# A change to a kernel

A Trainium2 kernel in raw Bass. Each change is traced through the code before it is run; then its result is given, and at the end why.

## The inputs

From the reference program:

~~~python
D_MODEL = 1024
BATCH = 1
SEQ = 512
DEPTH = 1
CHUNK = 64
Q_BLOCK = 128
MIX_WIDTH = D_MODEL
POOL_WIDTH = MIX_WIDTH // 2
POOL_WINDOWS = (2, 4, 8, 16)
POOL_GROUPS = len(POOL_WINDOWS)
POOL_GROUP_DIM = POOL_WIDTH // POOL_GROUPS
ATTN_WIDTH = MIX_WIDTH - POOL_WIDTH
DIFF_HEAD_DIM = 64
V_HEAD_DIM = 2 * DIFF_HEAD_DIM
N_DIFF_HEADS = ATTN_WIDTH // V_HEAD_DIM
IN_WIDTH = POOL_WIDTH + 3 * ATTN_WIDTH
D_FF = 2816
CONV_WIDTH = 3
ROPE_THETA = 10000.0
EPS = 1e-6
PLE_DIM = 256
ATT_HEADS = 8
ATT_HEAD_DIM = 64
KV_LATENT = 128
IDX_HEADS = 8
IDX_HEAD_DIM = 64
TOPK_MAX = 256
ATT_SCALE = ATT_HEAD_DIM ** -0.5
IDX_W_SCALE = (IDX_HEADS ** -0.5) * (IDX_HEAD_DIM ** -0.5)
REL_BUCKETS = 32
REL_MAX_DIST = 128
HG_HEADS = 4
HG_KEY_DIM = 128
HG_VAL_DIM = 128
ATT_WIDTH = ATT_HEADS * ATT_HEAD_DIM
IDX_Q_WIDTH = IDX_HEADS * IDX_HEAD_DIM
HG_KW = HG_HEADS * HG_KEY_DIM
HG_VW = HG_HEADS * HG_VAL_DIM
N_IN = sum(IN_SPLITS)
_drawn_inputs = setup_inputs
def setup_inputs(seed=0):
    out = dict(first_inputs(seed))
    for name, value in second_inputs(seed + 1).items():
        if name != "x":
            out[name + "_2"] = value
    return out
def setup_inputs(seed=0):
    import zlib
    import numpy as np
    out = dict(_drawn_inputs(seed))
    spreads = {}
    factors = {'lambda_k2': 6.949,
     'conv_b': 2.762,
     'rel_bias_2': 4.572,
     'kv_norm_g_2': 3.614,
     'kidx_norm_g_2': 3.128,
     'b_gate_2': 8.0,
     'ffn2_pre_g_2': 2.889,
     'ffn2_post_g_2': 4.305,
     'ple_pre_g_2': 18.262,
     'hgrn_lb_2': 3.087,
     'hgrn_norm_g_2': 4.877,
     'ple_post_g_2': 3.143}
    for name, (base, spread) in spreads.items():
        noise = np.random.default_rng([zlib.crc32(name.encode()), seed]).standard_normal(out[name].shape)
        drawn = base * np.exp(spread * noise) if base else spread * noise
        out[name] = __import__('jax').numpy.asarray(drawn.astype(out[name].dtype))
    for name, factor in factors.items():
        out[name] = (out[name] * factor).astype(out[name].dtype)
    return out
~~~

## The kernel

This version passes the check below. Parts that the changes do not touch are left out, as marked.

~~~python
from contextlib import ExitStack
import numpy as np
import concourse.bass as bass
from concourse import mybir
F32 = mybir.dt.float32
F32R = mybir.dt.float32r
BF16 = mybir.dt.bfloat16
I32 = mybir.dt.int32
ALU = mybir.AluOpType
ACT = mybir.ActivationFunctionType
AX_X = mybir.AxisListType.X
P = 128
T = 512
D = 1024
DC = D // P
FF = 2816
FC = FF // P
QB = T // P
EPS = 1e-6
HEADS = 4
DSA_HEADS = 8
DIFF_SCALE = 64 ** -0.5
# ... lines 23 to 38 left out
PARAMS = {}
# ... lines 40 to 46 left out
    PARAMS[_name] = (_at, _n)
    _at += _n
N_PARAMS = _at
# ... lines 50 to 59 left out
UNIT = {}
_at = 0
for _name, _n, _c in STAGES:
    UNIT[_name] = (_at, _n, _c)
# ... lines 64 to 67 left out
def spread(first_tile, end_tile, rates):
    steps, at, end = [], first_tile * DC, end_tile * DC
    for rate in rates:
        pieces, left = [], min(rate, end - at)
        while left:
            n = min(left, DC - at % DC)
            pieces.append((at // DC, at % DC, at % DC + n))
            at, left = at + n, left - n
        steps.append(pieces)
    assert at == end, (at, end)
    return steps
# ... lines 79 to 102 left out
_tiles("down1", 0, DC)
_tiles("up2", 0, AUX_BANKS, AUX_BANKS, BANKS)
_tiles("up2", AUX_BANKS, 2 * FC)
# ... lines 106 to 142 left out
IDX_STEPS = [(i, h) for i in (3, 2, 1) for h in range(DSA_HEADS)]
AFTER2 = {n: [] for n in range(len(TILES2))}
AFTER2[3].append(("stat", "ckv"))
AFTER2[4].append(("spread", "ckv"))
AFTER2[5] += [("stat", "kidx"), ("wturn", 0)]
AFTER2[6] += [("spread", "kidx"), ("ckvtok", 0)]
for _t in range(4):
    AFTER2[8 + _t] += [("qlat", 2 * _t), ("qlat", 2 * _t + 1)]
# ... lines 151 to 157 stand in the diff
            _aux(*_ev)
for _a in range(DSA_STEPS + 4):
    if _a < DSA_STEPS:
        _aux("logit", _a)
# ... lines 162 to 169 left out
STAT = {n: i for i, n in enumerate(
    ["norm1"] + [f"head{h}" for h in range(4)] + ["norm2", "final1", "pre1", "post1", "mixpre", "ckv", "kidx"]
    + [f"hgrn{h}" for h in range(4)] + ["postmix", "pre2", "post2", "plepre", "plepost"])}
SUM = {n: i for i, n in enumerate(n for n in (m.replace("head0", "head").replace("hgrn0", "hgrn") for m in STAT)
# ... lines 174 to 179 stand in the diff
                  ("pre2", 8), ("p", 2), ("plepre", 8)):
    SPLIT[_name] = _at
    _at += _n
def bucket(dist):
# ... lines 184 to 218 left out
def two_blocks(nc, ins, spill, bias_rows, out):
    with ExitStack() as ctx:
# ... lines 221 to 240 left out
        a_hi = keep("a_hi", [P, DC, T], F32R)
        y_at = keep.at[0]
        a_lo = keep("a_lo", [P, DC, T], F32R)
# ... lines 244 to 247 left out
        par = keep("par", [P, N_PARAMS])
        ident = keep("ident", [P, P])
        ones = keep("ones", [P, P])
        sum_sq = keep("sum_sq", [P, T])
        sq = keep("sq", [P, 2, T])
        chunk = keep("chunk", [P, 2, T])
        root = keep("root", [P, 4 * QB])
        inverse = keep("inverse", [P, 4 * QB])
        diagonal = keep("diagonal", [P, T])
        rstd = keep("rstd", [P, T])
        rstd_mix = keep("rstd_mix", [P, T])
        gate = keep("gate", [P, T])
        val = keep("val", [P, T])
        silu = keep("silu", [P, T])
        small = keep("small", [P, 64])
        lam_in = keep("lam_in", [P, 4, 64])
        y = placer(y_at, room_at)("y", [P, DC, T])
# ... lines 265 to 270 stand in the diff
        count = r1("count", [P, 4, PAD])
        cos = r1("cos", [P, T])
        sin = r1("sin", [P, T])
        q1 = r1("q1", [P, HEADS, T])
# ... lines 275 to 312 left out
        score = [tri] + [r2(f"score{i}", [P, (i + 1) * P]) for i in range(1, QB)]
# ... lines 314 to 345 left out
        bank = [ctx.enter_context(nc.psum_tensor(f"bank{i}", [P, T], F32)) for i in range(8)]
        stat_bank = bank[7]
# ... lines 348 to 353 left out
        def tile_read(stage, i):
            return tile_sem(stage, i), TILE[stage, i][1] + 1
# ... lines 356 to 363 left out
        def prm(name, i=0, rows=P):
            return par[0:rows, PARAMS[name][0] + i:PARAMS[name][0] + i + 1]
        def sem(name):
            return ctx.enter_context(nc.semaphore(name))
# ... lines 368 to 375 left out
        total_ready = sem("total_ready")
        root_ready = sem("root_ready")
        head_summed = sem("head_summed")
        diagonal_ready = sem("diagonal_ready")
        spread_ready = sem("spread_ready")
# ... lines 381 to 386 stand in the diff
        act_ready = sem("act_ready")
        x_ready = sem("x_ready")
        y_ready = sem("y_ready")
        x_loaded = [sem(f"x_loaded{k}") for k in range(DC)]
# ... lines 391 to 438 left out
        def _(sp):
            def load_unit(src, u, slot, size):
                sp.dma_start(raw[:, slot, 0:size], src).then_inc(raw_loaded[slot], 16)
            def load_stage(name):
                first, n, blocks = UNIT[name]
                src = ins["w_" + name]
# ... lines 445 to 483 left out
        def _(pool):
            def split_unit(u, size, it=0, per_loop=0):
                slot, half = u % SLOTS, u % SLOTS
                hi, lo, src = w_hi[:, half, 0:size], w_lo[:, half, 0:size], raw[:, slot, 0:size]
                pool.wait_ge(unit_high, u + 1 + it * per_loop)
                pool.tensor_tensor(lo, src, hi.bitcast(F32), ALU.subtract).then_inc(unit_split, 1)
# ... lines 490 to 502 left out
            def make_diff(e):
# ... lines 504 to 509 left out
                src = run[:, h % 2, max(0, l - 6), :].rearrange("p (n c) -> p n c", c=2 * b)
# ... lines 511 to 522 left out
            for a in range(DSA_STEPS + 4):
                if a < DSA_STEPS:
# ... lines 525 to 533 left out
                    pool.tensor_tensor(bias_mask[a % 2][:, 0:end], t_bias[:, h % 2, first_col:first_col + end],
                                       score[i][:, :], ALU.add).then_inc(bias_mask_ready, 1)
# ... lines 536 to 543 left out
        def _(pe):
            mm = nc.tensor.matmul
            def wait(pair):
                pe.wait_ge(pair[0], pair[1])
# ... lines 548 to 569 left out
            def fill(stage, pieces):
                for t, c0, c1 in pieces:
                    u, dst = UNIT[stage][0] + t, tile_bank(stage, t)
                    if c0 == 0:
                        wait_bank(stage, t)
                        pe.wait_ge(unit_split, u + 1)
                    for c in range(c0, c1):
                        cols = slice(c * P, (c + 1) * P)
                        wh, wl = w_hi[:, u % SLOTS, cols], w_lo[:, u % SLOTS, cols]
                        mm(dst[:, :], wh, a_hi[:, c, :], start=(c == 0), stop=False)
                        mm(dst[:, :], wh, a_lo[:, c, :], start=False, stop=False)
                        step = mm(dst[:, :], wl, a_hi[:, c, :], start=False, stop=(c == DC - 1))
                    if c1 == DC:
                        step.then_inc(unit_done, 1)
            def aux_wait(*name):
                n = AUX[name]
                if n >= AUX_BANKS:
                    pe.wait_ge(aux_free[n % AUX_BANKS], n // AUX_BANKS)
                return bank[BANKS + n % AUX_BANKS]
            def sum_columns(source, column=0):
                for j in range(QB):
                    step = mm(stat_bank[:, column + j:column + j + 1], source[:, j * P:(j + 1) * P], ones[:, 0:1],
                              start=True, stop=True)
                return step
            def stat_bank_free(name):
# ... lines 595 to 601 stand in the diff
                pe.wait_ge(head_sq, h + {"head": 1, "hgrn": 7}[group])
                if h == 0:
                    stat_bank_free(group + "0")
                sum_columns(sq[:, h % 2, :], QB * h).then_inc(total_ready if h == HEADS - 1 else head_summed, 1)
            def spread(name):
                pe.wait_ge(diagonal_ready, STAT[name] + 1)
                stat_bank_free(name)
                mm(stat_bank[:, :], ones[:, :], diagonal[:, :], start=True, stop=True).then_inc(spread_ready, 1)
            def total_x(name):
                sum_x(name)
                spread(name)
            def first_three(stage, split, hi=a_hi, lo=a_lo, spread_after=()):
                first = UNIT[stage][0]
                for i in range(3):
                    wait_bank(stage, i)
                pe.wait_ge(unit_split, first + 3)
                for k in range(DC):
                    pe.wait_ge(act_ready, SPLIT[split] + k + 1)
                    for i in range(3):
                        dst, cols = tile_bank(stage, i), slice(k * P, (k + 1) * P)
                        wh, wl = w_hi[:, (first + i) % SLOTS, cols], w_lo[:, (first + i) % SLOTS, cols]
                        mm(dst[:, :], wh, hi[:, k, :], start=(k == 0), stop=False)
                        mm(dst[:, :], wh, lo[:, k, :], start=False, stop=False)
                        step = mm(dst[:, :], wl, hi[:, k, :], start=False, stop=(k == DC - 1))
                        if k == DC - 1:
                            step.then_inc(unit_done, 1)
                    if spread_after and k == 0:
                        sum_head("head", HEADS - 1)
                    if k in spread_after:
                        spread(f"head{spread_after.index(k)}")
            def first_tiles(stage, split, summed=False):
                if summed:
                    sum_x(split)
                first_three(stage, split)
                if not summed:
                    sum_x(split)
# ... lines 638 to 648 stand in the diff
                        unit_blocks(first + j, blocks, tile_bank(stage, j), 0, a_hi, a_lo, True, True, it, 4)
            def down(stage, turn):
                first = UNIT[stage][0]
                with pe.Fori(0, DC // 4) as it:
                    for at, i in enumerate(DOWN_ORDER):
# ... lines 654 to 656 left out
                        if j == 0:
                            pe.wait_ge(hidden_ready, FC * turn + (half + 1) * DOWN_CHUNKS)
                        unit_blocks(first + at, DOWN_CHUNKS, tile_bank(stage, j),
                                    half * DOWN_CHUNKS, h_hi, h_lo, half == 0, half == 1, it, 8)
            def aux1(t):
                name = aux_of_tile1(t)
                dst = aux_wait(*name)
                wait(tile_read("proj1", t))
# ... lines 665 to 674 left out
            sum_x("norm1")
            for a in range(ATT_STEPS + 2):
                if a == 0:
                    fill("proj1", [(3, 0, 4)])
                    spread("norm1")
                    fill("proj1", [(3, 4, 7)])
                    for t in range(LEAD1):
                        aux1(t)
                if a < ATT_STEPS:
# ... lines 684 to 693 stand in the diff
                    fill("proj1", FILL1[a])
                    for t in AUX1[a]:
                        aux1(t)
                if 1 <= a <= ATT_STEPS:
                    dst = aux_wait("turn", a - 1)
# ... lines 699 to 703 left out
                if a < 2:
                    dst = aux_wait("bias", a)
# ... lines 706 to 723 left out
                if a == ATT_STEPS:
                    for g in range(len(WINDOWS)):
                        dst = aux_wait("pool", g)
                        pe.wait_ge(pool_ready, g + 1)
                        mm(dst[:, :], pool_w[:, g, :], pool_d[:, g, :], start=True, stop=True).then_inc(aux_ready, 1)
            first_three("wo", "mix1", spread_after=(1, 2, 3, 4))
            for i in range(3, DC):
# ... lines 731 to 737 stand in the diff
            pe.wait_ge(const2_loaded, 16 * 3)
            for i in range(AUX_BANKS):
                wait(tile_read("up2", i))
            for n in range(LEAD2):
                if n == 0:
                    first_tiles("proj2", "mixpre")
                if n > 3:
                    project("proj2", n)
                for kind, m in AFTER2[n]:
                    if kind == "stat":
                        pe.wait_ge(head_sq, 5 + (m == "kidx"))
                        stat_bank_free(m)
                        sum_columns(sq[:, int(m == "kidx"), :]).then_inc(total_ready, 1)
                    elif kind == "spread":
                        spread(m)
                    elif kind == "wturn":
                        dst = aux_wait(kind, m)
                        wait(tile_read("proj2", 2))
# ... lines 756 to 759 left out
                    elif kind == "ckvtok":
                        dst = aux_wait(kind, m)
# ... lines 762 to 765 left out
                    elif kind == "qlat":
                        dst = aux_wait(kind, m)
                        wait(tile_read("proj2", 7 + m // 2))
# ... lines 769 to 771 left out
                    elif kind == "vturn":
                        dst = aux_wait(kind, m)
                        wait(tile_read("proj2", 11 + m))
# ... lines 775 to 778 left out
                    else:
                        dst = aux_wait(kind, m)
                        i, h = IDX_STEPS[m]
                        pe.wait_ge(norm_ready, 2)
                        wait(tile_read("proj2", 3 + h // 2))
# ... lines 784 to 786 left out
            for a in range(DSA_STEPS + 4):
                if a < DSA_STEPS:
                    h, i = a // QB, a % QB
                    end = (i + 1) * P
                    dst = aux_wait("logit", a)
# ... lines 792 to 794 left out
                if 2 <= a < DSA_STEPS + 2:
                    b = a - 2
                    dst = aux_wait("turn2", b)
# ... lines 798 to 888 left out
            for i in range(DC):
# ... lines 890 to 892 left out
                if i == 0:
                    pe.wait_ge(act_ready, SPLIT["p"] + 2)
# ... lines 895 to 907 left out
        def _(act):
            fn = nc.scalar.activation
            def wait(pair):
                act.wait_ge(pair[0], pair[1])
            def unit_high_part(u, it=0, per_loop=0):
                if u >= LAST_UNIT:
                    return
                slot, size = u % SLOTS, BLOCKS_OF[u] * P
                act.wait_ge(raw_loaded[slot], 16 * (u // SLOTS + 1) + it * (16 * per_loop // SLOTS))
                fn(w_hi[:, slot, 0:size], raw[:, slot, 0:size], ACT.Copy).then_inc(unit_high, 1)
            def units_done(v, it=0, per_loop=0):
                act.wait_ge(unit_done, v + it * per_loop)
                if v + 2 not in EARLY:
                    unit_high_part(v + 2, it, per_loop)
            def tile_finished(stage, i):
                first = UNIT[stage][0]
                if not stage.startswith("down"):
                    units_done(first + i + 1)
                    return
                group = first + 8 * (i // 4)
                if i % 4 == 0:
                    for n in range(4):
                        units_done(group + n + 1)
                units_done(group + 5 + i % 4)
            def last_tile_finished(stage):
# ... lines 933 to 944 stand in the diff
                    root_ready, 1)
            def square_head(group, h, src):
                if h >= 2:
                    act.wait_ge(head_summed, h - 1 + (3 if group == "hgrn" else 0))
                fn(sq[:, h % 2, :], src[:, h, :], ACT.Square).then_inc(head_sq, 1)
            def high(c, dst):
                act.wait_ge(chunk_ready, c + 1)
                fn(dst, chunk[:, c % 2, :], ACT.Copy).then_inc(hi_ready, 1)
            def scaled_high(g, k):
                fn(a_hi[:, k, :], x[:, k, :], ACT.Copy, scale=prm(g, k)).then_inc(hi_ready, 1)
            def scaled_highs(stage, g, before, units):
                for k in range(DC):
                    act.wait_ge(x_ready, before + k + 1)
                    scaled_high(g, k)
                    square(stage, k, x[:, k, :], (x_ready, before + k + 1))
                    if k == 3:
                        unit_high_part(UNIT[units][0] + 3)
                take_root(stage, D)
                for n in range(2):
                    units_done(UNIT[units][0] + n + 1)
# ... lines 965 to 967 left out
            def keep_branch(stage, square_stage):
                for k in range(DC):
# ... lines 970 to 974 left out
                    fn(y[:, k, :], tile_bank(stage, k)[:, :], ACT.Copy).then_inc(tile_sem(stage, k), 1)
            for dst, name in ((rot[:, :], "c_rot"), (pool_w[:, :, :], "pool_w"), (count[:, :, :], "c_count"),
                              (onehot[:, :], "c_onehot"), (rel[:, :], "rel")):
                src = ins[name].rearrange("p (g c) -> p g c", g=4) if name == "c_count" else ins[name]
                act.dma_start(dst, src).then_inc(const1_loaded, 16)
# ... lines 980 to 998 left out
            def keep_tile1(t):
# ... lines 1000 to 1006 left out
                fn(unrot[:, r % 2, :], tile_bank("proj1", t)[:, :], ACT.Copy).then_inc(tile_sem("proj1", t), 1)
# ... lines 1008 to 1015 left out
            for a in range(ATT_STEPS + 2):
                if a < ATT_STEPS:
# ... lines 1018 to 1023 left out
                    for n in range(2):
                        act.wait_ge(neg_max, 2 * a + n + 1)
                        s = 2 * (a % 2) + n
                        fn(prob[:, a % 2, n, 0:end], aux_bank("score", a, n)[:, 0:end], ACT.Exp,
                           bias=small[:, 8 + s:9 + s], scale=DIFF_SCALE,
                           accum_out=small[:, 12 + s:13 + s]).then_inc(aux_sem("score", a, n), 1)
# ... lines 1030 to 1034 left out
                if 1 <= a <= ATT_STEPS:
                    act.wait_ge(aux_ready, AUX["turn", a - 1] + 1)
                    n = ((a - 1) % QB + 1) * P
                    fn(attn_t[:, (a - 1) % 2, 0:n], aux_bank("turn", a - 1)[:, 0:n], ACT.Copy).then_inc(
                        aux_sem("turn", a - 1), 1)
                if a < 2:
                    act.wait_ge(aux_ready, AUX["bias", a] + 1)
                    cols = slice(0, T) if a == 0 else slice(T, BIAS_COLS)
                    fn(bias_slot[:, cols], aux_bank("bias", a)[0:DSA_HEADS, 0:cols.stop - cols.start],
                       ACT.Copy).then_inc(aux_sem("bias", a), 1)
                if a == 1:
                    wait(aux_read("bias", 0))
                    wait(aux_read("bias", 1))
                    act.dma_start(bias_rows, bias_slot[:, :].rearrange("h (o c) -> h o c", o=1).broadcast_to(
                        [DSA_HEADS, P, BIAS_COLS])).then_inc(bias_out, 16)
                if a >= 2 and (a - 2) % QB == QB - 1:
                    h = (a - 2) // QB
                    act.wait_ge(head_ready, h + 1)
                    fn(o1[:, h, :], tile_bank("attn", h)[:, :], ACT.Copy).then_inc(tile_sem("attn", h), 1)
                    wait(tile_read("attn", h))
                    if h == 0:
                        act.wait_ge(sum_added, DC)
# ... lines 1057 to 1072 left out
            def silu_pairs(i, it=0, per_loop=0):
                first = UNIT["up1"][0]
                for j in (i, i + 1):
                    units_done(first + 2 * j + 1, it, 2 * per_loop)
                    units_done(first + 2 * j + 2, it, 2 * per_loop)
# ... lines 1078 to 1080 left out
            with act.Fori(0, FC // 2 - 2) as it:
                silu_pairs(2, it, 2)
            silu_pairs(FC - 2)
            for k in range(DC):
                if k == DC - 1:
# ... lines 1086 to 1094 stand in the diff
                def one(i, it=0, per_loop=0):
                    if i:
                        units_done(first + 2 * i + 1, it, 2 * per_loop)
                    act.wait_ge(tile_sem(stage, 2 * i), TILE[stage, 2 * i][1] + 1 + it * (2 * per_loop // BANKS))
                    fn(slots[i % 2][:, :], slots[i % 2][:, :], ACT.Silu).then_inc(silu_ready, 1)
                    if i:
                        units_done(first + 2 * i + 2, it, 2 * per_loop)
# ... lines 1102 to 1114 left out
            def load_bias(h):
                src = bias_rows[h]
# ... lines 1117 to 1124 left out
            fn(small[:, 36:40], small[:, 32:36], ACT.Sigmoid).then_inc(lam_exp, 1)
            def keep_gate(n):
# ... lines 1127 to 1129 left out
                fn(spill_slot[s % 2][:, :], tile_bank("proj2", n)[:, :], ACT.Copy).then_inc(tile_sem("proj2", n), 1)
                wait(tile_read("proj2", n))
                act.dma_start(spill[s], spill_slot[s % 2][:, :]).then_inc(spill_out[s % 2], 16)
            for n, name in enumerate(TILES2[:LEAD2]):
# ... lines 1134 to 1139 left out
                if kind in ("ckv", "kidx"):
                    wait(tile_read("proj2", n))
                    fn(sq[:, n, :], (ckv_raw, kidx_raw)[n][:, :], ACT.Square).then_inc(head_sq, 1)
                elif kind in SPILLED:
                    s = SPILLED[kind] + t
                    wait(tile_read("proj2", n))
# ... lines 1146 to 1170 left out
            for a in range(DSA_STEPS + 4):
# ... lines 1172 to 1177 left out
                if a < DSA_STEPS:
# ... lines 1179 to 1183 left out
                    fn(prob2[:, a % 2, 0:end], logit[:, a % 2, 0:end], ACT.Exp,
                       bias=small[:, 24 + a % 2:25 + a % 2],
# ... lines 1186 to 1221 left out
            for h in range(HEADS):
                for l, b in enumerate(LEVELS):
# ... lines 1224 to 1242 left out
                    if l >= 8:
                        for m in (7, 8):
# ... lines 1245 to 1247 left out
                            src = aux_bank("pair", h, m)
# ... lines 1249 to 1318 left out
        def _(dve):
            v = nc.vector
            steps = [0]
            def step(ins_, it=0, per_loop=0):
                steps[0] += 1
                ins_.then_inc(dve_step, 1)
                dve.wait_ge(dve_step, steps[0] + (it * per_loop if per_loop else 0))
            def wait(pair):
                dve.wait_ge(pair[0], pair[1])
            def invert(name, columns=QB):
                dve.wait_ge(root_ready, SUM[name] + 1)
                step(v.reciprocal(inverse[:, 0:columns], root[:, 0:columns]))
            def make_diagonal(column=0):
                v.tensor_tensor(diagonal[:, :].rearrange("p (j t) -> p j t", j=QB),
                                ident[:, :].rearrange("p (o t) -> p o t", o=1).broadcast_to([P, QB, P]),
                                inverse[:, column:column + QB].rearrange("p (j o) -> p j o", o=1).broadcast_to(
                                    [P, QB, P]), ALU.mult).then_inc(diagonal_ready, 1)
            def take_rstd(name, dst=rstd):
                n = STAT[name]
                dve.wait_ge(spread_ready, n + 1)
                v.tensor_copy(dst[:, :], stat_bank[:, :]).then_inc(rstd_ready, 1)
                dve.wait_ge(rstd_ready, n + 1)
            def norm_heads(group, src, g, before):
                invert(group, HEADS * QB)
                make_diagonal()
                for h in range(HEADS):
# ... lines 1345 to 1351 left out
                    if h:
                        dve.wait_ge(chunk_ready, c)
                    v.scalar_tensor_tensor(chunk[:, c % 2, :], src[:, h, :], g(h), rstd[:, :], ALU.mult,
                                           ALU.mult).then_inc(chunk_ready, 1)
                    made(c)
                low(before + HEADS - 1, a_lo[:, 3 + HEADS, :], a_hi[:, 3 + HEADS, :])
            def rsqrt(name):
                invert(name)
                make_diagonal()
                take_rstd(name)
            def low(c, dst, hi):
                dve.wait_ge(hi_ready, c + 1)
                v.tensor_tensor(dst, chunk[:, c % 2, :], hi.bitcast(F32), ALU.subtract).then_inc(act_ready, 1)
            def made(c):
                dve.wait_ge(chunk_ready, c + 1)
            def slot_free(c):
                if c >= 2:
                    dve.wait_ge(act_ready, c - 1)
            def split_unit(u, it=0, per_loop=0):
                slot, size = u % SLOTS, BLOCKS_OF[u] * P
                dve.wait_ge(unit_high, u + 1 + it * per_loop)
                v.tensor_tensor(w_lo[:, slot, 0:size], raw[:, slot, 0:size], w_hi[:, slot, 0:size].bitcast(F32),
                                ALU.subtract).then_inc(unit_split, 1)
            def scaled_low(stage, g, k):
                dve.wait_ge(hi_ready, SPLIT[stage] + k + 1)
                v.scalar_tensor_tensor(a_lo[:, k, :], x[:, k, :], prm(g, k), a_hi[:, k, :].bitcast(F32), ALU.mult,
                                       ALU.subtract).then_inc(act_ready, 1)
            def scaled_done(stage, units):
                dve.sem_inc(chunk_ready, DC)
                split_unit(UNIT[units][0] + 3)
                invert(stage)
                make_diagonal()
                if units.startswith("up"):
                    split_unit(UNIT[units][0] + 4)
                take_rstd(stage)
            def norm_to_split(name, stage, g):
                rsqrt(name)
                c0 = SPLIT[stage]
                for k in range(DC + 1):
                    if k < DC:
                        slot_free(c0 + k)
                        v.scalar_tensor_tensor(chunk[:, (c0 + k) % 2, :], x[:, k, :], prm(g, k), rstd[:, :],
                                               ALU.mult, ALU.mult).then_inc(chunk_ready, 1)
                    if k:
# ... lines 1396 to 1408 stand in the diff
                        split_unit(UNIT[stage][0] + 2 * k + n)
            def splits_after(stage, k):
                u = UNIT[stage][0]
                if stage.startswith("down"):
                    if k < DC - 2:
                        split_unit(u + 8 * (k // 4) + 7 + k % 4)
                elif 0 < k < DC - 1:
                    split_unit(u + k + 3)
            def late_splits(stage, k):
                u = UNIT[stage][0]
                if stage.startswith("down") and k == DC - 2:
                    split_unit(u + 2 * DC + 1)
# ... lines 1421 to 1434 stand in the diff
                for k in range(DC + 1):
                    if k < DC:
                        if last_read is not None:
                            wait(last_read(k))
                        if k >= 2:
                            dve.wait_ge(signal, before + k - 1)
                        step(v.scalar_tensor_tensor(chunk[:, k % 2, :], src[:, k, :], prm(g, k), rstd[:, :],
                                                    ALU.mult, ALU.mult))
                        v.tensor_tensor(x[:, k, :], x[:, k, :], chunk[:, k % 2, :], ALU.add).then_inc(signal, 1)
                    if k and square_stage:
                        add_square(square_stage, k - 1)
                    if k and split:
                        scaled_low(split[0], split[1], k - 1)
                        add_square(split[0], k - 1)
# ... lines 1449 to 1451 left out
            v.memset(neg_row[:, 64:P], 0.0)
            step(v.memset(one_row[:, :], 1.0))
            dve.wait_ge(par_loaded, 16)
            for k in range(DC):
# ... lines 1456 to 1461 stand in the diff
            dve.wait_ge(const1_loaded, 16 * 7)
            step(v.tensor_copy(angle[:, :], pos_i[:, :]))
            step(v.tensor_scalar(angle[:, :], angle[:, :], prm("inv_freq"), None, ALU.mult))
            step(v.tensor_scalar(turns[:, :], angle[:, :], float(1 / (2 * np.pi)), ROUND, ALU.mult, ALU.add))
            step(v.tensor_scalar(turns[:, :], turns[:, :], ROUND, None, ALU.subtract))
            for part in TURN_PARTS:
                step(v.scalar_tensor_tensor(angle[:, :], turns[:, :], -part, angle[:, :], ALU.mult, ALU.add))
            v.tensor_scalar(sin[:, :], angle[:, :], PI_BELOW, -PI_BELOW, ALU.min, ALU.max).then_inc(trig_in, 1)
            step(v.scalar_tensor_tensor(cos[:, :], angle[:, :], -1.0, angle[:, :], ALU.mult, ALU.max))
            v.tensor_scalar(cos[:, :], cos[:, :], -1.0, float(np.pi / 2), ALU.mult, ALU.add).then_inc(trig_in, 1)
            step(v.tensor_tensor(lam_in[:, 0:3:2, :], lam_in[:, 0:3:2, :], lam_in[:, 1:4:2, :], ALU.mult))
            v.tensor_reduce(small[:, 1:3], lam_in[:, 0:3:2, :], AX_X, ALU.add).then_inc(lam_sum, 1)
            lb = PARAMS["hgrn_lb0"][0]
            v.tensor_tensor(small[:, 32:36], par[:, lb:lb + 4], par[:, lb + 4:lb + 8], ALU.subtract).then_inc(
# ... lines 1476 to 1479 left out
            v.tensor_tensor(cos[:, :], cos[:, :], rstd[:, :], ALU.mult).then_inc(cos_scaled, 1)
            v.tensor_tensor(sin[:, :], sin[:, :], rstd[:, :], ALU.mult).then_inc(cos_scaled, 1)
            dve.wait_ge(cos_scaled, 2)
            def take_tile1(t):
# ... lines 1484 to 1493 left out
                v.tensor_tensor(dst, tile_bank("proj1", t)[:, :], rstd[:, :], ALU.mult).then_inc(
                    tile_sem("proj1", t), 1)
            def rotate(t):
# ... lines 1497 to 1499 left out
                wait(tile_read("proj1", t))
# ... lines 1501 to 1507 left out
                v.tensor_tensor(dst, dst, rope_a[:, :], ALU.add).then_inc(rope_done, 1)
                dve.wait_ge(rope_done, r + 1)
            def pool_difference(t):
                g = TILES1[t][1]
                w = WINDOWS[g]
                wait(tile_read("proj1", t))
                token = pool_in[:, g % 2, PAD:]
                src, shift, n = pool_in[:, g % 2, :], 1, 0
                while shift < w:
                    to = pool_s[:, n % 2, :]
                    step(v.tensor_tensor(to[:, PAD:], src[:, PAD:], src[:, PAD - shift:PAD + T - shift], ALU.add))
                    src, shift, n = to, 2 * shift, n + 1
# ... lines 1520 to 1522 left out
                v.tensor_tensor(diff_[:, 0:w], rope_a[:, 0:w], token[:, 0:w], ALU.subtract).then_inc(pool_ready, 1)
# ... lines 1524 to 1536 left out
                        step(v.tensor_reduce(small[:, 6:7], aux_bank("score", a, n)[:, 0:end], AX_X, ALU.max))
# ... lines 1538 to 1565 left out
            for g in range(4):
# ... lines 1567 to 1571 left out
                dve.sem_inc(aux_sem("pool", g), 1)
                dve.sem_inc(chunk_ready, 1)
# ... lines 1574 to 1586 left out
            def conv_pairs(turn, it=0, skip=0):
# ... lines 1588 to 1590 left out
                for j in range(2):
                    for n, dst in ((0, gate), (1, val)):
# ... lines 1593 to 1595 left out
                        v.tensor_tensor(b[:, :], tile_bank("up1", tile)[:, :], rstd[:, :], ALU.mult).then_inc(
# ... lines 1597 to 1606 left out
                        if n == 0:
                            dve.sem_inc(gate_ready, 1)
# ... lines 1609 to 1611 left out
                    v.tensor_scalar(hidden_at(h_hi, it, at), val[:, :], 1.0, None, ALU.mult).then_inc(high_done, 1)
                    dve.wait_ge(high_done, it * 2 + (at + 1))
                    v.tensor_tensor(hidden_at(h_lo, it, at), val[:, :], hidden_at(h_hi, it, at).bitcast(F32),
                                    ALU.subtract).then_inc(hidden_ready, 1)
                    dve.wait_ge(hidden_ready, it * 2 + (at + 1))
            conv_pairs(0, skip=2)
            at_loop = steps[0]
            with dve.Fori(0, FC // 2 - 2) as it:
                conv_pairs(1, it)
# ... lines 1621 to 1640 stand in the diff
                        n = FC * turn + 2 * at + j + 1
                        dve.wait_ge(unit_done, u0 + 2 * j + 1 + it * 4)
                        v.tensor_tensor(slots[j][:, :], bank[g][:, :], rstd[:, :], ALU.mult).then_inc(bank_free[g], 1)
                        if 2 * j >= skip:
                            split_unit(u0 + 2 * j + 3, it, 4)
                        dve.wait_ge(unit_done, u0 + 2 * j + 2 + it * 4)
                        v.tensor_tensor(val[:, :], bank[u][:, :], rstd[:, :], ALU.mult).then_inc(bank_free[u], 1)
                        dve.wait_ge(bank_free[u], u_uses + 1 + it)
                        dve.wait_ge(silu_ready, n + it * 2)
                        step(v.tensor_tensor(val[:, :], slots[j][:, :], val[:, :], ALU.mult), it, 2)
                        v.tensor_scalar(hidden_at(h_hi, it, 2 * at + j), val[:, :], 1.0, None, ALU.mult).then_inc(
                            high_done, 1)
                        dve.wait_ge(high_done, n + it * 2)
                        v.tensor_tensor(hidden_at(h_lo, it, 2 * at + j), val[:, :],
                                        hidden_at(h_hi, it, 2 * at + j).bitcast(F32), ALU.subtract).then_inc(
                            hidden_ready, 1)
# ... lines 1657 to 1667 stand in the diff
                    wait(tile_done(stage, k))
                    splits_after(stage, k)
                    add_square(square_stage, k)
                    late_splits(stage, k)
            hiddens("up2", 1)
            branch_kept("down2", "post1")
            add_branch("post1", "ffn1_post_g", y, lambda k: tile_read("down2", k), x_ready, DC,
                       split=("mixpre", "mix_pre_g"))
            dve.sem_inc(chunk_ready, DC)
# ... lines 1677 to 1680 left out
            def take_tile2(n):
# ... lines 1682 to 1700 left out
                v.tensor_tensor(dst, tile_bank("proj2", n)[:, :], rstd_mix[:, :], ALU.mult).then_inc(
                    tile_sem("proj2", n), 1)
            def norm_keys(name):
                n, src, dst, g = {"ckv": (0, ckv_raw, ckv, "kv_norm_g"),
                                  "kidx": (1, kidx_raw, kidx, "kidx_norm_g")}[name]
                rsqrt(name)
                wait(tile_read("proj2", n))
                v.scalar_tensor_tensor(dst[:, :], src[:, :], prm(g), rstd[:, :], ALU.mult, ALU.mult).then_inc(
# ... lines 1709 to 1713 left out
            def selected(i):
                v.tensor_scalar(score[i][:, :], score[i][:, :], -2e38, NEG, ALU.is_gt, ALU.mult).then_inc(
                    selected_ready, 1)
                dve.wait_ge(selected_ready, QB - i)
            def index_step(s):
                i, h = IDX_STEPS[s]
                w = (i + 1) * P
                wait(aux_read("idx", s))
# ... lines 1722 to 1724 left out
                else:
                    v.scalar_tensor_tensor(score[i][:, :], relu[:, s % 2, 0:w], widx[:, i, h:h + 1],
                                           score[i][:, :], ALU.mult, ALU.add).then_inc(relu_used, 1)
# ... lines 1728 to 1891 left out
            add_branch("postmix", "mix_post_g", y, lambda k: tile_read("out", k), x_ready, 2 * DC,
                       split=("pre2", "ffn2_pre_g"))
# ... lines 1894 to 1905 left out
            add_branch("post2", "ffn2_post_g", y, lambda k: tile_read("down3", k), x_ready, 3 * DC,
                       split=("plepre", "ple_pre_g"))
# ... lines 1908 to 1936 left out
def _layout(i):
    w2 = i["w_in_2"][0]
    at = {}
# ... lines 1940 to 1942 left out
        at[name] = pos
# ... lines 1944 to 1973 left out
    par = {
# ... lines 1975 to 1999 left out
def kernel(**inputs):
# ... lines 2001 to 2004 left out
    ins = {name: nc.dram_tensor(f"in_{name}", a.shape, mybir.dt.from_np(a.dtype), kind="ExternalInput").ap()
           for name, a in arrays.items()}
    spill = nc.dram_tensor("spill", (28, P, T), F32, kind="Internal").ap()
    bias_rows = nc.dram_tensor("bias_rows", (DSA_HEADS, P, BIAS_COLS), F32, kind="Internal").ap()
# ... lines 2009 to 2012 left out
~~~

## The check

Each version is built for the chip and then run in the instruction-level simulator with its race detector on. The run must end, and the outputs must be finite and agree with the reference within bounds. A version can fail by a data race, a semaphore race, a deadlock, NaN or inf, wrong values, a read of memory that it has not written, or a refusal by the build. The simulator fills memory that was never written with NaN and refuses most reads of bytes that still belong to an earlier tile.

## Change 1, to the kernel above

~~~diff
--- before.py
+++ after.py
@@ -151,7 +151,7 @@
     AFTER2[12 + _t].append(("vturn", _t))
 _room = TILES2.index("gate0") - 1 - 7
 for _s in range(len(IDX_STEPS)):
-    AFTER2[7 + _s * _room // (len(IDX_STEPS) - 1)].append(("idx", _s))
+    AFTER2[7 + _s // 2 * _room // (len(IDX_STEPS) // 2 - 1)].append(("idx", _s))
 for _n in AFTER2:
     for _ev in AFTER2[_n]:
         if _ev[0] not in ("stat", "spread"):
@@ -174,6 +174,10 @@
                                   if n.rstrip("123") == n or n.rstrip("123") not in ("head", "hgrn"))}
 SQUARE = {n: 8 * i for i, n in enumerate(
     ["norm1", "norm2", "final1", "pre1", "post1", "mixpre", "postmix", "pre2", "post2", "plepre", "plepost"])}
+def square_at(stage, k):
+    if stage in ("final1", "pre1"):
+        return SQUARE["final1"] + 2 * k + (stage == "pre1")
+    return SQUARE[stage] + k
 SPLIT = {}
 _at = 0
 for _name, _n in (("norm1", 8), ("mix1", 8), ("norm2", 8), ("pre1", 8), ("mixpre", 8), ("y", 8), ("merged", 8),
@@ -265,6 +269,9 @@
         spill_slot = [gate, val]
         logf = silu
         bias_mask = [sum_sq, diagonal]
+        sums = {"pre1": val}
+        both_g = small[:, 48:56]
+        folded = small[:, 56:60]
         r1 = placer(room_at, room_end)
         rot = r1("rot", [P, P])
         pool_w = r1("pool_w", [P, 4, P])
@@ -381,6 +388,7 @@
         rstd_ready = sem("rstd_ready")
         sq_ready = sem("sq_ready")
         sum_added = sem("sum_added")
+        folded_ready = sem("folded_ready")
         head_sq = sem("head_sq")
         chunk_ready = sem("chunk_ready")
         hi_ready = sem("hi_ready")
@@ -595,7 +603,7 @@
                 if STAT[name]:
                     pe.wait_ge(rstd_ready, STAT[name])
             def sum_x(name):
-                pe.wait_ge(sum_added, SQUARE[name] + DC)
+                pe.wait_ge(sum_added, square_at(name, DC - 1) + 1)
                 stat_bank_free(name)
                 sum_columns(sum_sq).then_inc(total_ready, 1)
             def sum_head(group, h):
@@ -638,11 +646,23 @@
                 fill(stage, [(3, 0, 4)])
                 spread(split)
                 fill(stage, [(3, 4, DC)])
+            def folded_tiles(stage):
+                first_three(stage, "pre1")
+                sum_x("final1")
+                pe.wait_ge(sum_added, square_at("pre1", DC - 1) + 1)
+                sum_columns(sums["pre1"], QB).then_inc(total_ready, 1)
+                fill(stage, [(3, 0, 3)])
+                spread("final1")
+                fill(stage, [(3, 3, DC)])
+                spread("pre1")
             def hidden(stage, split, aux_before, summed=False):
                 first, n, blocks = UNIT[stage]
                 for b in range(AUX_BANKS):
                     pe.wait_ge(aux_free[b], (aux_before - b + AUX_BANKS - 1) // AUX_BANKS)
-                first_tiles(stage, split, summed)
+                if split == "pre1":
+                    folded_tiles(stage)
+                else:
+                    first_tiles(stage, split, summed)
                 with pe.Fori(0, n // 4 - 1) as it:
                     for j in range(4, 8):
                         wait_bank(stage, j, it)
@@ -684,10 +704,11 @@
                     h, i = a // QB, a % QB
                     end = (i + 1) * P
                     pe.wait_ge(rope_done, 2 * h + 2)
-                    for n in range(2):
-                        dst = aux_wait("score", a, n)
+                    scores = [aux_wait("score", a, n) for n in range(2)]
+                    for n, dst in enumerate(scores):
                         rows = slice(64 * n, 64 * n + 64)
                         mm(dst[:, 0:end], q1[rows, h, i * P:end], k1[rows, h, 0:end], start=True, stop=False)
+                    for dst in scores:
                         mm(dst[:, end - 64:end], neg_row[0:1, :], one_row[0:1, :], start=False,
                            stop=True).then_inc(aux_ready, 1)
                 if 0 < a < ATT_STEPS:
@@ -731,7 +752,6 @@
                 project("wo", i)
             hidden("up1", "norm2", AUX["pool", len(WINDOWS) - 1] + 1, summed=True)
             down("down1", 0)
-            total_x("final1")
             hidden("up2", "pre1", AUX["pool", len(WINDOWS) - 1] + 1)
             down("down2", 1)
             total_x("post1")
@@ -933,12 +953,12 @@
                 v = UNIT[stage][0] + UNIT[stage][1]
                 unit_high_part(v + 2)
                 act.wait_ge(unit_done, v)
-            def square(stage, k, src, made):
-                q = SQUARE[stage] + k
+            def square(stage, k, src, made, scale=1.0):
+                q = square_at(stage, k)
                 wait(made)
                 if q >= 2:
                     act.wait_ge(sum_added, q - 1)
-                fn(sq[:, q % 2, :], src, ACT.Square).then_inc(sq_ready, 1)
+                fn(sq[:, q % 2, :], src, ACT.Square, scale=scale).then_inc(sq_ready, 1)
             def take_root(name, width, columns=QB):
                 act.wait_ge(total_ready, SUM[name] + 1)
                 fn(root[:, 0:columns], stat_bank[:, 0:columns], ACT.Sqrt, bias=prm("eps"), scale=1.0 / width).then_inc(
@@ -1086,9 +1106,17 @@
                     last_tile_finished("down1")
                 else:
                     tile_finished("down1", k)
+                wait(tile_read("down1", k))
+                fn(a_hi[:, k, :], x[:, k, :], ACT.Copy, scale=both_g[:, k:k + 1]).then_inc(hi_ready, 1)
                 square("final1", k, x[:, k, :], tile_read("down1", k))
+                square("pre1", k, x[:, k, :], tile_read("down1", k), prm("norm_final_g", k))
+            unit_high_part(UNIT["up2"][0] + 3)
+            act.wait_ge(total_ready, SUM["pre1"] + 1)
             take_root("final1", D)
-            scaled_highs("pre1", "ffn1_pre_g", 0, "up2")
+            act.wait_ge(folded_ready, 1)
+            fn(root[:, 0:QB], folded, ACT.Sqrt, bias=prm("eps"), scale=1.0 / D).then_inc(root_ready, 1)
+            for n in range(2):
+                units_done(UNIT["up2"][0] + n + 1)
             def silus(stage, turn):
                 first = UNIT[stage][0]
                 slots = [gate, silu]
@@ -1396,13 +1424,14 @@
                         made(c0 + k - 1)
                         low(c0 + k - 1, a_lo[:, k - 1, :], a_hi[:, k - 1, :])
             def add_square(stage, k):
-                q = SQUARE[stage] + k
+                q = square_at(stage, k)
+                total = sums[stage] if stage in sums else sum_sq
                 dve.wait_ge(sq_ready, q + 1)
                 if k == 0:
-                    v.tensor_copy(sum_sq[:, :], sq[:, q % 2, :]).then_inc(sum_added, 1)
+                    v.tensor_copy(total[:, :], sq[:, q % 2, :]).then_inc(sum_added, 1)
                 else:
                     dve.wait_ge(sum_added, q)
-                    v.tensor_tensor(sum_sq[:, :], sum_sq[:, :], sq[:, q % 2, :], ALU.add).then_inc(sum_added, 1)
+                    v.tensor_tensor(total[:, :], total[:, :], sq[:, q % 2, :], ALU.add).then_inc(sum_added, 1)
             def splits_before(stage, k):
                 if stage.startswith("down") and k % 4 == 0:
                     for n in range(3, 7):
@@ -1421,14 +1450,21 @@
                     split_unit(u + 2 * DC + 2)
                 if not stage.startswith("down") and k == DC - 1:
                     split_unit(u + DC + 2)
-            def add_tiles(stage, square_stage):
+            def add_tiles(stage, square_stage, folded_to=None):
                 for k in range(DC):
                     splits_before(stage, k)
                     wait(tile_done(stage, k))
                     v.tensor_tensor(x[:, k, :], x[:, k, :], tile_bank(stage, k)[:, :], ALU.add).then_inc(
                         tile_sem(stage, k), 1)
                     splits_after(stage, k)
+                    if folded_to:
+                        dve.wait_ge(hi_ready, SPLIT[folded_to] + k + 1)
+                        v.scalar_tensor_tensor(a_lo[:, k, :], x[:, k, :], both_g[:, k:k + 1],
+                                               a_hi[:, k, :].bitcast(F32), ALU.mult, ALU.subtract).then_inc(
+                            act_ready, 1)
                     add_square(square_stage, k)
+                    if folded_to:
+                        add_square(folded_to, k)
                     late_splits(stage, k)
             def add_branch(name, g, src, last_read, signal, before, square_stage=None, split=None):
                 rsqrt(name)
@@ -1456,6 +1492,8 @@
                 scaled_low("norm1", "norm_mix_g", k)
                 add_square("norm1", k)
             dve.sem_inc(chunk_ready, DC)
+            final, pre = PARAMS["norm_final_g"][0], PARAMS["ffn1_pre_g"][0]
+            step(v.tensor_tensor(both_g, par[:, final:final + DC], par[:, pre:pre + DC], ALU.mult))
             for name, factor in (("attn_norm_g", 1.0 - LAM_INIT), ("ffn1_post_g", 0.5), ("ffn2_post_g", 0.5)):
                 first, n = PARAMS[name]
                 step(v.tensor_scalar(par[:, first:first + n], par[:, first:first + n], factor, None, ALU.mult))
@@ -1621,20 +1659,30 @@
             assert steps[0] - at_loop == per
             steps[0] += per * (FC // 2 - 3)
             conv_pairs(FC // 2 - 1)
-            add_tiles("down1", "final1")
-            rsqrt("final1")
-            for k in range(DC + 1):
-                if k < DC:
-                    v.scalar_tensor_tensor(x[:, k, :], x[:, k, :], prm("norm_final_g", k), rstd[:, :], ALU.mult,
-                                           ALU.mult).then_inc(x_ready, 1)
-                if k:
-                    scaled_low("pre1", "ffn1_pre_g", k - 1)
-                    add_square("pre1", k - 1)
-            scaled_done("pre1", "up2")
+            add_tiles("down1", "final1", "pre1")
+            dve.sem_inc(chunk_ready, DC)
+            split_unit(UNIT["up2"][0] + 3)
+            invert("final1")
+            pre_sum = stat_bank[:, QB:2 * QB]
+            dve.wait_ge(total_ready, SUM["pre1"] + 1)
+            step(v.tensor_tensor(folded, pre_sum, inverse[:, 0:QB], ALU.mult))
+            v.tensor_tensor(folded, folded, inverse[:, 0:QB], ALU.mult).then_inc(folded_ready, 1)
+            dve.wait_ge(folded_ready, 1)
+            make_diagonal()
+            take_rstd("final1", rstd_mix)
+            dve.wait_ge(root_ready, SUM["pre1"] + 1)
+            step(v.reciprocal(inverse[:, QB:2 * QB], root[:, 0:QB]))
+            step(v.tensor_tensor(inverse[:, QB:2 * QB], inverse[:, QB:2 * QB], inverse[:, 0:QB], ALU.mult))
+            make_diagonal(QB)
+            split_unit(UNIT["up2"][0] + 4)
+            take_rstd("pre1")
+            def finish_norm(k):
+                v.scalar_tensor_tensor(x[:, k, :], x[:, k, :], prm("norm_final_g", k), rstd_mix[:, :], ALU.mult,
+                                       ALU.mult).then_inc(x_ready, 1)
             def hiddens(stage, turn):
                 first = UNIT[stage][0]
                 slots = [gate, silu]
-                def pairs(at, it=0, skip=0):
+                def pairs(at, it=0, skip=0, finish=()):
                     u0 = first + 4 * at
                     for j in range(2):
                         (g, g_uses), (u, u_uses) = TILE[stage, 4 * at + 2 * j], TILE[stage, 4 * at + 2 * j + 1]
@@ -1657,11 +1705,18 @@
                         dve.wait_ge(hidden_ready, n + it * 2)
                         if 2 * j + 1 >= skip:
                             split_unit(u0 + 2 * j + 4, it, 4)
-                pairs(0, skip=2)
-                with dve.Fori(0, FC // 2 - 2) as it:
-                    pairs(1, it)
-                steps[0] += 2 * (FC // 2 - 3)
+                        for k in finish[j:j + 1]:
+                            finish_norm(2 * k)
+                            finish_norm(2 * k + 1)
+                lead = 2 if stage == "up2" else 1
+                for at in range(lead):
+                    pairs(at, skip=2 * (at == 0), finish=(2 * at, 2 * at + 1) if stage == "up2" else ())
+                with dve.Fori(0, FC // 2 - 1 - lead) as it:
+                    pairs(lead, it)
+                steps[0] += 2 * (FC // 2 - 2 - lead)
                 pairs(FC // 2 - 1)
+                if stage == "up2":
+                    dve.wait_ge(x_ready, DC)
             def branch_kept(stage, square_stage):
                 for k in range(DC):
                     splits_before(stage, k)
~~~

### Trace

1. Hunks in order.
- `AFTER2`: the 24 `idx` events are placed in pairs.
- `square_at`: interleaves the `final1` and `pre1` squares, affecting `sq`, `sq_ready` and `sum_added`.
- Aliases: `sums["pre1"] = val`, `both_g = small[:, 48:56]`, `folded = small[:, 56:60]`.
- One semaphore, `folded_ready`.
- PE: `sum_x` uses `square_at`. `folded_tiles` replaces `first_tiles` for `pre1`, using `stat_bank` columns 0:4 and 4:8. The attention scores are reordered over two aux banks. `total_x("final1")` is removed.
- ACT: `square` gains a scale. The `down1` loop writes `a_hi` and squares twice, and a root is taken of `folded`.
- DVE: `add_square` picks its total, `add_tiles` writes `a_lo`, and `both_g` is computed early. The `final1`/`pre1` section is rewritten. `hiddens` peels one more pair and finishes `x` there.

2. Idx placement. For s = 0, 1 the slot is 7; for s = 22, 23 it is 7 + `_room`. The old formula has the same ends. An idx event needs `norm_ready` 2 and tile `3 + h // 2`, at most 6, all before n = 7. Does pairing overfill three aux banks? At n = 8 two `qlat` and up to two `idx` events may follow each other. PE and the `AUX` numbering both walk `AFTER2`, and `aux_wait` holds the fourth until its bank is read. The consumer loops are left out, so their order cannot be confirmed; the printed `index_step` waits by name and alternates `relu[:, s % 2]`. No printed line makes a cycle.

3. Square numbering. `SQUARE["final1"]` is 16. `final1` takes 16, 18, …, 30 and `pre1` takes 17, 19, …, 31; `post1` starts at 32. ACT k = 0: q = 16 waits `sum_added` 15, and q = 17 waits 16. Middle, k = 3: q = 22 waits 21 and q = 23 waits 22, which DVE reaches after `pre1` k = 2 (q = 21). Last: q = 31 waits 30. DVE alternates `add_square(final1, k)` and `add_square(pre1, k)`, the same order as ACT. Slots are 0 for `final1` and 1 for `pre1`, each reused only after its consumer. `sum_x("final1")` waits 31, the second sum 32. Counts close.

4. Accumulator `val`. At k = 0 DVE copies into `val`. Its last users are the `conv_pairs` operations, closed by `dve.wait_ge(hidden_ready, ...)`. Later additions wait `sum_added >= q`, which covers the previous `val` write. PE reads it after `sum_added` 32. DVE next writes `val` in `hiddens`, after waiting `total_ready` for `pre1`. Closed.

5. `a_hi`/`a_lo` during `down1`. Can PE still be reading them for `up1`? `down` reads `h_hi, h_lo`, and tile 0 of `down1` completes after all `up1` matmuls, since the Trainium skill's TensorE page says MATMULs complete in program order. ACT waits `tile_read("down1", k)` and writes `a_hi`. DVE waits `hi_ready` `SPLIT["pre1"] + k + 1`, which also follows its own `x` write through ACT. `y` starts at `a_lo` and is written only in `keep_branch`. `both_g` is stepped far earlier, before `tile_read`, and before the loop that rescales parameters.

6. Could ACT and DVE block each other in that loop? At k = 0 ACT issues highs 3 to 6 and then group + 7 in `tile_finished`, before waiting for DVE's addition. DVE splits 3 to 6, adds, splits u + 7, then waits for `a_hi`. At k = 4 ACT must have passed square 23, which needs 22 additions, all from k ≤ 2. At k = 6 the late split of `up2` + 1 matches `units_done(first + 15)`, which gives high first + 17. At k = 7 `last_tile_finished` gives `up2` + 2, matching the last late split. Then ACT makes high `up2` + 3 and DVE splits it after its additions. `units_done(first + 2)` then makes `up2` + 4, which DVE splits after `make_diagonal(QB)`; ACT gets there once `folded_ready` is 1, set earlier on DVE. No cycle.

7. `stat_bank`. PE writes columns 0:4 after `rstd_ready` `STAT["final1"]`, i.e. after the `norm2` copy. It then writes 4:8. ACT waits the second `total_ready` before reading 0:4, so no read overlaps a PE write. DVE reads `pre_sum` only after `invert("final1")`, whose `root_ready` follows ACT's read; ACT's second Sqrt reads SBUF. The ACT/DVE collision named in the PSUM page therefore does not occur. Each column matmul is a complete `start=True, stop=True` write; clearing bits leaves the data, per that page.

8. The spreads. PE fills three blocks of unit 3 (split already requested) and waits `diagonal_ready` for `final1`. `make_diagonal()` follows DVE's read of `pre_sum`, so the full-bank write is ordered. `take_rstd` then waits the spread, so `make_diagonal(QB)` cannot overwrite a diagonal still being read. `spread("pre1")` waits `rstd_ready` `STAT["pre1"]`, which the `rstd_mix` copy gives. The PE fill (3, 3, 8) needs nothing new, and `stat_bank` is not a fill bank.

9. Same-engine data on DVE. The first `folded` multiply is in `step`; the second waits `folded_ready`. Both reciprocals and the product use `step`. ACT's second write of `root` follows `folded_ready`, after `invert` finished reading. Only one operand of the `pre_sum` product is in PSUM, as the PSUM page allows. `inverse` and `root` are 16 wide, so 4:8 fits.

10. Arithmetic. Squares of `x * g_final` sum to S. The second variance is S r² / D, exactly `folded / D` with two factors of `inverse`. The final factor is r · r2, and `a` is `x * g_final * g_pre`. So `rstd` yields the old product, with eps in both places. The per-partition scale on Square is an ordinary pointer operand.

11. `finish_norm`. Pairs 0 and 1 give `finish` (0, 1) and (2, 3); each entry handles 2k and 2k + 1, so k = 0 to 7 once each. `rstd_mix` was waited for. ACT's last `x` reads precede `sq_ready` 32. `x_ready` reaches 8 and is waited before `branch_kept`; `add_branch("post1", ..., x_ready, DC)` expects 8.

12. Loop counts. FC // 2 = 11. For `up2`: pairs 0, 1, eight trips from pair 2, then pair 10. Extra steps 2 · 7 = 14 match eight trips with two steps each. For the other stage: nine trips, extra 16, as before. Pair 0 splits units +5 and +6; pair 1 splits +7 to +10. The silu count for at = 2 starts at `FC * turn + 5`, in sequence. Banks repeat every four tiles after the leading ones.

13. Score reorder. Both `aux_wait` calls precede two matmuls on adjacent aux indices, hence different banks of three. Each mask matmul accumulates in its own bank, whose bits the other bank's start does not clear. The increments keep order 0, 1. Does the earlier wait block? The bank of index n + 1 was last used by n − 2, an earlier event whose reader had to finish before score 1 in the old order too. A cycle would need that read between the two score reads on one engine; the printed ACT lines have none, and DVE lines 1538 to 1565 are left out.

14. `small[:, 48:60]`. Printed users reach column 39; others are left out. This remains a small doubt, with the consumer order of step 2.

15. Weighing: no printed fault stands. The riskiest new access is DVE's read of `stat_bank[:, QB:2 * QB]` beside ACT's root and PE's spread. It is closed by `dve.wait_ge(total_ready, SUM["pre1"] + 1)` after `invert("final1")`, and by the diagonal being made later. A pass is expected, with aux ordering as the residual risk.

Verdict before the run: it passes the check (chance of passing: 80 in 100).

### Result

The version passed the check. It also gave the right result on a Trainium2 chip.

## Why change 1 passed

A near version failed with a data race:

~~~text
PsumBankConflict: PSUM bank conflict (core 0): Activation READ(bank7) and the earlier PE WRITE(bank7) both use PSUM bank 7, partitions 0-31, and nothing orders them: the earlier instruction is PE instruction #2444 and engine Activation is only synchronized with PE instructions through #2440.
Prior Instruction I-2749 :  PE Matmult out=[dt.float32@bank7_set+7:[[512, 128], [1, 1]]] in=[dt.float32@ones_59_set:[[128, 128], [1, 1]], dt.float32@val_69_set+384:[[512, 128], [1, 128]]] start_tensor_calc=True stop_tensor_calc=True tile_size=(128, 128) tile_position=(0, 0)  update:S[total_ready]++1
[cut]
~~~

From that version to this one:

~~~diff
--- before.py
+++ after.py
@@ -1112,4 +1112,5 @@
                 square("pre1", k, x[:, k, :], tile_read("down1", k), prm("norm_final_g", k))
             unit_high_part(UNIT["up2"][0] + 3)
+            act.wait_ge(total_ready, SUM["pre1"] + 1)
             take_root("final1", D)
             act.wait_ge(folded_ready, 1)
~~~

The easiest place to break is `stat_bank` (bank 7). `folded_tiles` writes columns 0:4 by `sum_x("final1")`, then at once writes columns 4:8 by `sum_columns(sums["pre1"], QB)`. `take_root("final1", D)` alone waits only `SUM["final1"] + 1`, which the first sum already meets. ACT could then read `stat_bank[:, 0:columns]` while PE writes other columns of the same bank.

The added `act.wait_ge(total_ready, SUM["pre1"] + 1)` holds ACT until the second sum is complete. The near version lacks exactly that line. Its message names the PE write at `bank7_set+7` from `val_69_set+384`. That is j = 3 of the second sum, column 4 + 3, carrying `total_ready`++. ACT was synchronized only through #2440, four instructions before #2444. The message gives the rule as bank and partitions 0-31; the PSUM page states it as bank × quadrant, so disjoint columns give no protection.

Later uses are ordered too. DVE reads `pre_sum` after `invert("final1")`, whose `root_ready` follows ACT's read. PE's `spread("final1")` waits for a diagonal made after that DVE read. `spread("pre1")` waits `rstd_ready`, raised by the copy into `rstd_mix`.

In the kernel before the change `final1` and `pre1` each had one sum between `stat_bank_free` and the root, so the wait inside `take_root` was enough for them.

The trace in hindsight. The forecast was right. Step 7 decided it: "ACT waits the second `total_ready` before reading 0:4" is the protection whose removal raised the conflict. Step 15 credits the DVE wait and the later diagonal but leaves out that ACT line. Steps 2, 13 and 14 rested partly on left-out lines: the idx consumers, DVE's reads between scores, and users of `small[:, 48:60]`. "up to two `idx` events" in step 2 also depends on `_room`, which cannot be formed from the printed code. The pass settles these doubts for this check: no deadlock, race or wrong value arose there. The right result on the chip is a separate observation.

To carry over. When two reductions are put back to back into different columns of one PSUM bank, check that a reader on another engine waits for the last write into the bank and not only for the columns it reads.
